# A change to a kernel

A Trainium2 kernel in raw Bass. Each change is traced through the code before it is run; then its result is given, and at the end why.

## The inputs

From the reference program:

~~~python
D_MODEL = 1024
BATCH = 1
SEQ = 4096
DEPTH = 1
N_MEM = 256
D_MIX = D_MODEL
D_GLA = D_MIX // 2
GLA_HEADS = 4
GLA_DK = (D_GLA // 2) // GLA_HEADS
GLA_DV = D_GLA // GLA_HEADS
GLA_RANK = 16
GLA_NORMALIZER = 16.0
CHUNK = 64
D_POOL = D_MIX // 4
POOL_WINDOWS = (2, 4, 8, 16)
POOL_GROUP = D_POOL // len(POOL_WINDOWS)
D_MEM = D_MIX - D_GLA - D_POOL
MEM_HEADS = 4
MEM_DH = D_MEM // MEM_HEADS
EPS = 1e-6
SPLIT_SIZES = (
    GLA_HEADS * GLA_DK,
    GLA_HEADS * GLA_DK,
    D_GLA,
    GLA_RANK,
    D_GLA,
    D_POOL,
    D_POOL,
    D_MEM,
    D_MEM,
)
D_IN = int(sum(SPLIT_SIZES))
SPLIT_IDX = [int(i) for i in np.cumsum(SPLIT_SIZES)[:-1]]
kernel_name = "hybrid_gla_pool_memxattn_block"
_drawn_inputs = setup_inputs
def setup_inputs(seed: int = 0) -> dict:
    key = jax.random.key(seed)
    ks = jax.random.split(key, 14)
    f = jnp.float32
    return {
        "x": jax.random.normal(ks[0], (BATCH, SEQ, D_MODEL), f),
        "mem": jax.random.normal(ks[1], (BATCH, N_MEM, D_MODEL), f),
        "norm_g": 1.0 + 0.02 * jax.random.normal(ks[2], (D_MODEL,), f),
        "w_in": jax.random.normal(ks[3], (D_MODEL, D_IN), f) * D_MODEL ** -0.5,
        "w_gk_up": jax.random.normal(ks[4], (GLA_RANK, GLA_HEADS * GLA_DK), f) * GLA_RANK ** -0.5,
        "b_gk": 0.01 * jax.random.normal(ks[5], (GLA_HEADS * GLA_DK,), f),
        "gla_norm_g": 1.0 + 0.02 * jax.random.normal(ks[6], (GLA_DV,), f),
        "pool_w": jax.random.normal(ks[7], (len(POOL_WINDOWS), POOL_GROUP, POOL_GROUP), f) * POOL_GROUP ** -0.5,
        "pool_scale": 1.0 + 0.02 * jax.random.normal(ks[8], (D_POOL,), f),
        "mem_norm_g": 1.0 + 0.02 * jax.random.normal(ks[9], (D_MODEL,), f),
        "w_mem_kv": jax.random.normal(ks[10], (D_MODEL, 2 * D_MEM), f) * D_MODEL ** -0.5,
        "w_out": jax.random.normal(ks[11], (D_MIX, D_MODEL), f) * D_MIX ** -0.5,
        "final_g": 1.0 + 0.02 * jax.random.normal(ks[12], (D_MODEL,), f),
    }
def setup_inputs(seed=0):
    import zlib
    import numpy as np
    out = dict(_drawn_inputs(seed))
    spreads = {}
    factors = {'norm_g': 3.26,
     'b_gk': 52.401,
     'gla_norm_g': 194.51,
     'pool_scale': 110.64,
     'mem_norm_g': 63.144,
     'final_g': 24.219}
    for name, (base, spread) in spreads.items():
        noise = np.random.default_rng([zlib.crc32(name.encode()), seed]).standard_normal(out[name].shape)
        drawn = base * np.exp(spread * noise) if base else spread * noise
        out[name] = __import__('jax').numpy.asarray(drawn.astype(out[name].dtype))
    for name, factor in factors.items():
        out[name] = (out[name] * factor).astype(out[name].dtype)
    return out
~~~

## The kernel

This version passes the check below. Parts that the changes do not touch are left out, as marked.

~~~python
from contextlib import ExitStack
import numpy as np
import concourse.bass as bass
from concourse import mybir
ALU = mybir.AluOpType
ACT = mybir.ActivationFunctionType
AX = mybir.AxisListType
F32 = mybir.dt.float32
F16 = mybir.dt.float16
I32 = mybir.dt.int32
BF16 = mybir.dt.bfloat16
RMAX = bass.bass_isa.ReduceOp.absmax
P = 128
D = 1024
KT = D // P
TB = 256
NT = TB // P
CHUNK = 64
NC = TB // CHUNK
HEADS = 4
DK = 64
DV = 128
RANK = 16
NPAIR = HEADS // 2
NMEM = 256
MT = NMEM // P
HALO = 16
EPS = 1e-6
NORMALIZER = 16.0
QSCALE = DK ** -0.5
MSCALE = 64 ** -0.5
CQ, CK, CV, CG, CU, CGP, CGM, CQM, CLR = 0, 256, 512, 1024, 1536, 1792, 2048, 2304, 2560
DIN = CLR + RANK
WIDE = CLR
TOP = 14
EXP_MASK = 0x7F800000
SCALE_FIELD = float((127 + TOP + 127) << 23)
INV_FIELD = float(-(TOP << 23))
TINY = 2.0 ** -100
XBITS = 10
QBITS = 5 + XBITS + 5 + TOP + 1 - 15
MEM_AFTER = 5
EXP_LN = "natural_log_exp_and_others"
O_X, O_XN, O_MIX, O_T, O_U, O_QB = 0, 8192, 16384, 24576, 33024, 35200
O_KD, O_KE, O_V, O_WO, O_GATE = 39296, 41344, 43392, 47488, 80256
O_MHL, O_KAB, O_ST, O_S, O_Y, O_QM, O_END = 88448, 96640, 100736, 104832, 109952, 114048, 116096
O_TAIL = DIN * KT * 4
def hybrid_block(nc, xt, x, memt, w_in, w_ut, w_gk_up, vecs, pool_w, counts, w_mem, w_out, final_g, out):
    NB = xt.shape[0]
    ctx = ExitStack()
    with ctx:
        def sb(name, shape, dt):
            return ctx.enter_context(nc.sbuf_tensor(name, shape, dt))
        def sem(name):
            return ctx.enter_context(nc.semaphore(name))
        whl = sb("whl", [P, 2, KT, WIDE], F16)
        wlr = sb("wlr", [P, KT, 2 * RANK], F16)
        arena = sb("arena", [P, O_END // 4], F32)
        ident = sb("ident", [P, P], F32)
        ident16 = sb("ident16", [P, P], F16)
        ones = sb("ones", [P, P], F32)
# ... lines 62 to 69 left out
        eps = sb("eps", [P, 2], F32)
# ... lines 71 to 76 left out
        wmx = sb("wmx", [P, 2, KT], F32)
        small = sb("small", [P, 16], F32)
        ysum, yr, mmax = small[:, 0:2], small[:, 2:4], small[:, 4:8]
        kvmax = small[:, 8:12]
        idle = small[:, 12:15]
        g_in, g_mem, b_gk, g_out = vec[:, 0:8], vec[:, 8:16], vec[:, 16:18], vec[:, 18:26]
        def view(off, shape, dt):
            size = int(np.prod(shape)) * (2 if dt in (F16, BF16) else 4)
            ap = arena[:, off // 4:(off + size) // 4]
            if dt != F32:
                ap = ap.bitcast(dt)
            if len(shape) == 2:
                ap = ap.rearrange("p (a b) -> p a b", b=shape[1])
            if len(shape) == 3:
                ap = ap.rearrange("p (a b c) -> p a b c", b=shape[1], c=shape[2])
            if len(shape) == 4:
                ap = ap.rearrange("p (a b c d) -> p a b c d", b=shape[1], c=shape[2], d=shape[3])
            return ap
        xb = view(O_X, [KT, TB], F32)
        xn = view(O_XN, [2, KT, TB], F16)
        mixed = view(O_MIX, [KT, TB], F32)
        sq = view(O_MIX, [KT, TB], F32)
# ... lines 99 to 114 left out
        wo = view(O_WO, [2, KT, D], F16)
# ... lines 116 to 120 left out
        S = view(O_S, [NC + 1, NPAIR, P], F32)
        yb = view(O_Y, [D], F32)
        qst = view(O_QM, [NPAIR, 2, TB], F16)
        wraw = view(0, [KT, DIN], F32)
        woraw = view(O_TAIL, [KT, D], F32)
        memb = view(O_TAIL, [KT, NMEM], F32)
        wmraw = view(O_TAIL + 8192, [KT, 512], F32)
        wflat = whl[:, :, :, :].rearrange("p a b c -> p (a b c)").bitcast(F32)
        wut = wflat[:, 0:2048].rearrange("p (a b) -> p a b", a=2)
# ... lines 130 to 132 left out
        bank = [ctx.enter_context(nc.psum_tensor(f"bank{i}", [P, 512], F32)) for i in range(8)]
# ... lines 134 to 136 left out
        def col(n):
            return sca[:, n:n + 1]
        s_w, i_w, s_o, i_o, s_m, i_m, sc_in, sc_q, sc_out = (col(n) for n in range(9))
# ... lines 140 to 142 left out
        gs = sca[:, 12:20]
        e_tmp = col(20)
        m_tmp = col(21)
        d_vec, d_mem, d_wut, d_wout, d_x, d_res, d_store = (
            sem(n) for n in ("d_vec", "d_mem", "d_wut", "d_wout", "d_x", "d_res", "d_store"))
# ... lines 148 to 152 left out
        max_in, max_all, hi_w, lo_w, hi_v, lo_v, hi_k, lo_k, hi_o, lo_o, scaled = (
            sem(n) for n in ("max_in", "max_all", "hi_w", "lo_w", "hi_v", "lo_v", "hi_k", "lo_k", "hi_o", "lo_o",
                             "scaled"))
        low_rank, qm_hi, qm_lo = (sem(n) for n in ("low_rank", "qm_hi", "qm_lo"))
        pe_lr, pe_q, pe_k, pe_logit, pe_v, pe_p2, pe_out, pe_ket, pe_sc, pe_ms, pe_st, pe_rb, pe_pt, pe_o, pe_msq, pe_pv = (
            sem(n) for n in ("pe_lr", "pe_q", "pe_k", "pe_logit", "pe_v", "pe_p2", "pe_out", "pe_ket", "pe_sc",
                             "pe_ms", "pe_st", "pe_rb", "pe_pt", "pe_o", "pe_msq", "pe_pv"))
        lr_out, abs_ok, expabs, softplus, eb_ok, enb_ok, ebl_ok, v_out, p2_out, y_sq, y_ln, y_r, x_sq = (
            sem(n) for n in ("lr_out", "abs_ok", "expabs", "softplus", "eb_ok", "enb_ok", "ebl_ok", "v_out",
                             "p2_out", "y_sq", "y_ln", "y_r", "x_sq"))
        ket_out, p_exp, p_hi, rb_ln, rb_ok, x_hi, o_sq, o_ln, o_r, m_hi = (
            sem(n) for n in ("ket_out", "p_exp", "p_hi", "rb_ln", "rb_ok", "x_hi", "o_sq", "o_ln", "o_r", "m_hi"))
# ... lines 165 to 167 left out
        sT_ok, max_ok, nmax_ok, rs_ok, pn_ok, s_ok, pt_out, xn_ok, og_ok, mix_g, mix_m, mix_p, mmax_ok, m_sc, m_lo = (
            sem(n) for n in ("sT_ok", "max_ok", "nmax_ok", "rs_ok", "pn_ok", "s_ok", "pt_out", "xn_ok", "og_ok",
                             "mix_g", "mix_m", "mix_p", "mmax_ok", "m_sc", "m_lo"))
        w_sum, halo_ok, sq_add, p_lo, x_lo, m_all, s_carry = (
            sem(n) for n in ("w_sum", "halo_ok", "sq_add", "p_lo", "x_lo", "m_all", "s_carry"))
        block = ctx.enter_context(nc.Block())
        def wait_split(eng, k):
            eng.wait_ge(hi_w, k + 1)
            eng.wait_ge(lo_w, k + 1)
        def run_blocks(eng, step, tail):
            step(0, True, False)
            with eng.Fori(1, NB - 1) as i:
                step(i, False, False)
            step(NB - 1, False, True)
            tail(NB)
        @block.sync
        def _(sp):
# ... lines 185 to 187 left out
            sp.dma_start(up2[RANK:2 * RANK, :], w_gk_up).then_inc(d_vec, 16)
            sp.dma_start(fg[:, :], final_g.partition_broadcast(P)).then_inc(d_vec, 16)
            sp.dma_start(memb, memt).then_inc(d_mem, 16)
            sp.dma_start(wmraw, w_mem).then_inc(d_mem, 16)
            sp.dma_start(wut, w_ut).then_inc(d_wut, 16)
            sp.wait_ge(cleared, 1)
            for g in range(4):
                h = g % 2
                sp.dma_start(pwb[64 * h:64 * h + 64, g // 2, 64 * h:64 * h + 64], pool_w[g]).then_inc(d_wut, 16)
            for k in range(KT):
                sp.dma_start(wraw[:, k, 0:CU], w_in[:, k, 0:CU]).then_inc(d_w[k], 16)
                sp.dma_start(wraw[:, k, CGP:DIN], w_in[:, k, CU:DIN - 256]).then_inc(d_w[k], 16)
            sp.wait_ge(memk_done, 1)
            sp.wait_ge(memv_done, 1)
            sp.dma_start(woraw, w_out).then_inc(d_wout, 16)
            wait_split(sp, 0)
            sp.dma_start(xb, xt[0]).then_inc(d_x, 16)
            def outputs(j, t):
                rows = bass.ds(j * TB + t * P, P)
                if isinstance(j, int) and j == 0 and t == 0:
                    sp.wait_ge(lo_o, KT)
                    sp.wait_ge(hi_o, KT)
                else:
                    sp.wait_ge(d_store, (j * NT + t) * 16)
                sp.dma_start(yb, x[rows, :]).then_inc(d_res, 16)
                sp.wait_ge(y_ok, j * NT + t + 1)
                sp.dma_start(out[rows, :], yb).then_inc(d_store, 16)
            def step(i, first, last):
                if not last:
                    sp.wait_ge(x_hi, 2 * (i + 1))
                    sp.wait_ge(x_lo, 2 * (i + 1))
                    sp.dma_start(xb, xt[i + 1] if first else xt[bass.ds(i + 1, 1)].rearrange(
                        "a p k t -> (a p) k t")).then_inc(d_x, 16)
                if not first:
                    for t in range(NT):
                        outputs(i - 1, t)
            def tail(n):
                for t in range(NT):
                    outputs(n - 1, t)
                sp.wait_ge(d_store, 16 * NT * n)
            run_blocks(sp, step, tail)
        @block.tensor
        def _(pe):
# ... lines 231 to 249 left out
            mm.then_inc(memv_done, 1)
            def rms_sum(n):
                pe.wait_ge(sq_add, 3 * (n + 1))
                nc.tensor.matmul(bank[3][:, 0:TB], ones[:, :], sq[:, 0, :], start=True, stop=True).then_inc(pe_rb, 1)
            rms_sum(0)
            def split(ap, tiles, parts):
                last = (tiles - 1, 2)
                for k in range(tiles):
                    for n, (a, b) in enumerate(((0, 0), (0, 1), (1, 0))):
                        lhs, rhs = parts(k, a, b)
                        mm = nc.tensor.matmul(ap, lhs, rhs, start=k == 0 and n == 0, stop=(k, n) == last)
                return mm
            def features(b, c0):
                for j in range(2):
                    c = c0 + j * P
                    mm = split(bank[b][:, j * TB:(j + 1) * TB], KT,
                               lambda k, p, r, c=c: (whl[:, p, k, c:c + P], xn[:, r, k, :]))
                return mm
            def out_proj(j, n):
                t, h = n // 2, n % 2
                if n == 0:
                    pe.wait_ge(m_hi, j + 1)
                    pe.wait_ge(m_lo, j + 1)
                if n >= 2:
                    pe.wait_ge(y_add, 4 * j + n + 3)
                split(bank[h][:, :], KT, lambda k, p, r: (mhl[:, p, k, t * P:(t + 1) * P],
                                                          wo[:, r, k, h * 512:(h + 1) * 512])).then_inc(pe_out, 1)
            def bank_free(i, first, b):
                if first:
                    return
                pe.wait_ge(y_add, 4 * i - 1 + b)
            def step(i, first, last):
                if first:
                    wait_split(pe, KT - 1)
                    pe.wait_ge(low_rank, 3)
                    pe.wait_ge(lo_v, 1)
                    pe.wait_ge(lo_k, 4)
                pe.wait_ge(x_hi, 2 * (i + 1))
                pe.wait_ge(x_lo, 2 * (i + 1))
                bank_free(i, first, 0)
                for r in range(2):
                    for k in range(KT):
                        mm = nc.tensor.matmul(bank[0][0:2 * RANK, 0:TB], wlr[:, k, :], xn[:, r, k, :],
                                              start=r == 0 and k == 0, stop=r == 1 and k == KT - 1)
                mm.then_inc(pe_lr, 1)
                bank_free(i, first, 1)
                features(1, CQ).then_inc(pe_q, 1)
                pe.wait_ge(rb_ok, i + 1)
                pe.wait_ge(lr_out, i + 1)
                for j in range(2):
# ... lines 300 to 302 left out
                if not first:
                    pe.wait_ge(mix_m, i)
                features(2, CK).then_inc(pe_k, 1)
                for t in range(NT):
                    if t == 1:
# ... lines 308 to 340 left out
                def mem_scores(n):
                    t, p, b = n // NPAIR, n % NPAIR, 2 + n % 2
                    if n < 2:
                        pe.wait_ge(p2_out, 5 * (i + 1))
                        pe.wait_ge(qm_lo, 2 * (i + 1))
                    else:
                        pe.wait_ge(p_exp, 4 * i + n - 1)
                    for h in range(2):
                        for r in range(2):
                            mm = nc.tensor.matmul(bank[b][:, h * NMEM:(h + 1) * NMEM], qst[:, p, h, t * P:(t + 1) * P],
                                                  kst[:, p, h, r, :], start=r == 0, stop=r == 1)
                    mm.then_inc(pe_ms, 1)
                def states(t, b):
                    for h in range(HEADS):
                        mm = nc.tensor.matmul(bank[b][:, h * DV:(h + 1) * DV], kab[:, t * HEADS + h, :, :],
                                              v[:, t, h * DV:(h + 1) * DV], start=True, stop=True)
                    mm.then_inc(pe_st, 1)
                def turn_p(n, b):
                    pe.wait_ge(p_hi, 4 * i + n + 1)
                    pe.wait_ge(p_lo, 4 * i + n + 1)
                    for h in range(2):
                        for m in range(MT):
                            for r in range(2):
                                j = (h * MT + m) * 2 + r
                                mm = nc.tensor.transpose(b16[b][:, j * P:(j + 1) * P],
                                                         phl[n % 2][:, r, h, m * P:(m + 1) * P], ident16[:, :])
                    mm.then_inc(pe_pt, 1)
# ... lines 368 to 380 left out
                def head_ms(p):
                    pe.wait_ge(o_sq, 2 * i + p + 1)
                    nc.tensor.matmul(bank[6 + p][:, :], ones[:, :], osq[p], start=True,
                                     stop=True).then_inc(pe_msq, 1)
                def quarter(n):
                    if not first:
                        if n < 2:
                            pe.wait_ge(p2_out, 5 * i + 3 + n)
                        out_proj(i - 1, n)
# ... lines 390 to 434 left out
            def tail(n):
                for b in range(4):
                    if b < 2:
                        bank_free(n, False, b)
                    out_proj(n - 1, b)
            run_blocks(pe, step, tail)
        @block.scalar
        def _(act):
# ... lines 443 to 450 left out
            act.wait_ge(built, 3)
            nc.scalar.activation(rmem, bank[0][:, 0:NMEM], ACT.Ln, bias=eps[:, 0:1], scale=1.0 / D).then_inc(mem_ln, 1)
            act.wait_ge(mem_ln, 1)
            nc.scalar.activation(rmem, rmem, ACT.Exp, scale=-0.5).then_inc(mem_r, 1)
            act.wait_ge(memk_done, 1)
            act.wait_ge(memv_done, 1)
            act.wait_ge(scaled, 1)
            nc.scalar.activation(vm[:, 0, :, :], vraw, ACT.Copy, scale=s_v).then_inc(hi_v, 1)
            for h in range(2):
                r = slice(64 * h, 64 * h + 64)
                for half in range(2):
                    nc.scalar.activation(kst[64 * half:64 * half + 64, :, h, 0, :], kraw[r, :, :], ACT.Copy,
                                         scale=s_k[r, :]).then_inc(hi_k, 1)
            act.wait_ge(scaled, 2)
            def hi_tile(k):
                nc.scalar.activation(whl[:, 0, k, :], wraw[:, k, 0:WIDE], ACT.Copy, scale=gs[:, k:k + 1]).then_inc(hi_w, 1)
            def squares(n):
                act.wait_ge(d_x, 16 * (n + 1))
                nc.scalar.activation(sq, xb, ACT.Square).then_inc(x_sq, 1)
            def rstd(n):
                act.wait_ge(pe_rb, n + 1)
                nc.scalar.activation(sq[:, 1, :], bank[3][:, 0:TB], ACT.Ln, bias=eps[:, 0:1],
                                     scale=1.0 / D).then_inc(rb_ln, 1)
                act.wait_ge(rb_ln, n + 1)
                nc.scalar.activation(sq[:, 1, :], sq[:, 1, :], ACT.Exp, bias=eps[:, 1:2],
                                     scale=-0.5).then_inc(rb_ok, 1)
            def x_parts(n):
                act.wait_ge(xn_ok, n + 1)
                if not isinstance(n, int) or n:
                    act.wait_ge(pe_pv, n)
                for h in range(2):
                    k = slice(h * KT // 2, (h + 1) * KT // 2)
                    nc.scalar.activation(xn[:, 0, k, :], xb[:, k, :], ACT.Copy).then_inc(x_hi, 1)
            for k in range(5):
                hi_tile(k)
            wait_split(act, 2)
            act.wait_ge(low_rank, 3)
            squares(0)
            for k in range(5, KT):
                hi_tile(k)
            rstd(0)
            x_parts(0)
            def mixed_hi(n):
                act.wait_ge(m_sc, n + 1)
                if isinstance(n, int) and n == NB - 1:
                    act.wait_ge(pe_out, 4 * n)
                nc.scalar.activation(mhl[:, 0, :, :], mixed, ACT.Copy, scale=s_m).then_inc(m_hi, 1)
            def norm_y(j, t):
                act.wait_ge(y_add, 4 * (j + 1) + 2 * t + 2)
                act.wait_ge(pe_ms, 4 * (j + 1))
                nc.scalar.activation(junk, yb, ACT.Square, accum_out=ysum[:, 0:1]).then_inc(y_sq, 1)
                act.wait_ge(y_sq, 2 * j + t + 1)
                nc.scalar.activation(yr[:, 1:2], ysum[:, 0:1], ACT.Ln, bias=eps[:, 0:1],
                                     scale=1.0 / D).then_inc(y_ln, 1)
                act.wait_ge(y_ln, 2 * j + t + 1)
                nc.scalar.activation(yr[:, 0:1], yr[:, 1:2], ACT.Exp, scale=-0.5).then_inc(y_r, 1)
            def step(i, first, last):
                act.wait_ge(pe_lr, i + 1)
                if not first:
                    act.wait_ge(mix_g, 2 * i)
                nc.scalar.activation(lrs[0:2 * RANK, :], bank[0][0:2 * RANK, 0:TB], ACT.Copy,
                                     scale=sc_in[0:2 * RANK, :]).then_inc(lr_out, 1)
                act.wait_ge(z_ok, 2 * (i + 1))
                nc.scalar.activation(ta, tm, ACT.Abs).then_inc(abs_ok, 1)
                act.wait_ge(abs_ok, i + 1)
                nc.scalar.activation(ta, ta, ACT.Exp, scale=-1.0).then_inc(expabs, 1)
                act.wait_ge(expabs, i + 1)
                nc.scalar.activation(ta, ta, ACT.Ln, bias=1.0).then_inc(softplus, 1)
                act.wait_ge(b_ok, 2 * (i + 1))
                nc.scalar.activation(te, tb, ACT.Exp, scale=1.0 / NORMALIZER).then_inc(eb_ok, 1)
                nc.scalar.activation(ta, tb, ACT.Exp, scale=-1.0 / NORMALIZER).then_inc(enb_ok, 1)
                act.wait_ge(bl_ok, i + 1)
                nc.scalar.activation(tm, tm, ACT.Exp, scale=1.0 / NORMALIZER).then_inc(ebl_ok, 1)
                if first:
                    act.wait_ge(scaled, 3)
                    for k in range(KT):
                        nc.scalar.activation(wo[:, 0, k, :], woraw[:, k, :], ACT.Copy,
                                             scale=g_out[:, k:k + 1]).then_inc(hi_o, 1)
                for t in range(NT):
                    act.wait_ge(pe_v, 2 * i + t + 1)
                    nc.scalar.activation(v[:, t, :], bank[t][:, :], ACT.Copy, scale=sc_in).then_inc(v_out, 1)
                    if t == 0 and not first:
                        mixed_hi(i - 1)
                if first:
                    act.wait_ge(lo_o, KT)
                    act.wait_ge(hi_o, KT)
                def silu(n, b, g):
                    act.wait_ge(pe_p2, 6 * i + n)
                    nc.scalar.activation(gate[:, g:g + 2, :], bank[b][:, :].rearrange("p (a t) -> p a t", a=2),
                                         ACT.Silu, scale=sc_in).then_inc(p2_out, 1)
                silu(1, 2, 0)
                silu(2, 3, 2)
                act.wait_ge(pe_p2, 6 * i + 3)
                act.wait_ge(halo_ok, i + 1)
                nc.scalar.activation(ub[:, :, HALO:], bank[0][:, :].rearrange("p (a t) -> p a t", a=2), ACT.Copy,
                                     scale=sc_in).then_inc(p2_out, 1)
                silu(4, 1, 4)
                silu(5, 2, 6)
# ... lines 549 to 580 left out
                def p_hi_of(n):
                    act.wait_ge(pn_ok, 4 * i + n + 1)
                    if n >= 2:
                        act.wait_ge(pe_pt, 4 * i + n - 1)
                    nc.scalar.activation(phl[n % 2][:, 0, :, :], pr[n % 2], ACT.Copy).then_inc(p_hi, 1)
# ... lines 586 to 611 left out
            def tail(n):
                mixed_hi(n - 1)
                norm_y(n - 1, 0)
                norm_y(n - 1, 1)
            run_blocks(act, step, tail)
        @block.vector
        def _(dve):
# ... lines 619 to 623 left out
            def after(ins):
                steps[0] += 1
                ins.then_inc(max_in, 1)
                dve.wait_ge(max_in, steps[0])
            def exponents(src, s, inv, m_tmp=m_tmp, e_tmp=e_tmp):
                after(nc.vector.tensor_scalar(m_tmp, src, TINY, None, ALU.max))
                after(nc.vector.tensor_scalar(e_tmp.bitcast(I32), m_tmp.bitcast(I32), EXP_MASK, None, ALU.bitwise_and))
                nc.vector.tensor_scalar(s.bitcast(I32), e_tmp.bitcast(I32), -1.0, SCALE_FIELD, ALU.mult, ALU.add)
                after(nc.vector.tensor_scalar(inv.bitcast(I32), e_tmp.bitcast(I32), INV_FIELD, None, ALU.add))
            def normalise(n):
                dve.wait_ge(rb_ok, n + 1)
                r = sq[:, 1:2, :].broadcast_to([P, KT, TB])
                nc.vector.tensor_tensor(xb, xb, r, ALU.mult).then_inc(xn_ok, 1)
# ... lines 637 to 669 left out
            nc.vector.scalar_tensor_tensor(vm[:, 1, :, :], vraw, s_v, vm[:, 0, :, :], ALU.mult,
                                           ALU.subtract).then_inc(lo_v, 1)
            dve.wait_ge(hi_k, 4)
            for h in range(2):
                r = slice(64 * h, 64 * h + 64)
                for half in range(2):
                    nc.vector.scalar_tensor_tensor(kst[64 * half:64 * half + 64, :, h, 1, :], kraw[r, :, :], s_k[r, :],
                                                   kst[r, :, h, 0, :], ALU.mult, ALU.subtract).then_inc(lo_k, 1)
            dve.wait_ge(scaled, 2)
            for k in range(KT):
                dve.wait_ge(hi_w, k + 1)
                nc.vector.scalar_tensor_tensor(whl[:, 1, k, :], wraw[:, k, 0:WIDE], gs[:, k:k + 1],
                                               whl[:, 0, k, :], ALU.mult, ALU.subtract).then_inc(lo_w, 1)
                if k == KT - 2:
                    normalise(0)
            dve.wait_ge(d_wout, 16)
            for k in range(KT):
                a = nc.vector.tensor_reduce(wmx[:, 1, k:k + 1], woraw[:, k, :], AX.X, ALU.max, apply_absolute_value=True)
            after(a)
            after(nc.vector.tensor_tensor(wmx[:, 1, :], wmx[:, 1, :], g_out, ALU.mult))
            nc.vector.tensor_reduce(mmax[:, 1:2], wmx[:, 1, :], AX.X, ALU.max,
                                    apply_absolute_value=True).then_inc(mmax_ok, 1)
            dve.wait_ge(max_all, 3)
            exponents(mmax[:, 2:3], s_o, i_o)
            after(nc.vector.tensor_scalar(g_out, g_out, s_o, None, ALU.mult))
            nc.vector.tensor_copy(mmax[:, 3:4], mmax[:, 2:3]).then_inc(scaled, 1)
            def mixed_lo(n):
                dve.wait_ge(m_all, n + 1)
                nc.vector.tensor_scalar(m_tmp, mmax[:, 2:3], TINY, None, ALU.max).then_inc(m_tiny, 1)
                dve.wait_ge(m_tiny, n + 1)
                nc.vector.tensor_scalar(e_tmp.bitcast(I32), m_tmp.bitcast(I32), EXP_MASK, None,
                                        ALU.bitwise_and).then_inc(m_exp, 1)
                dve.wait_ge(m_exp, n + 1)
                nc.vector.tensor_scalar(i_m.bitcast(I32), e_tmp.bitcast(I32), INV_FIELD, None,
                                        ALU.add).then_inc(m_inv, 1)
                nc.vector.tensor_scalar(s_m.bitcast(I32), e_tmp.bitcast(I32), -1.0, SCALE_FIELD, ALU.mult,
                                        ALU.add).then_inc(m_sc, 1)
                dve.wait_ge(m_inv, n + 1)
                nc.vector.tensor_scalar(sc_out, i_m, i_o, None, ALU.mult).then_inc(sc_ok, 1)
                dve.wait_ge(m_hi, n + 1)
                nc.vector.scalar_tensor_tensor(mhl[:, 1, :, :], mixed, s_m, mhl[:, 0, :, :], ALU.mult,
                                               ALU.subtract).then_inc(m_lo, 1)
            def add_rows(j, n):
                t, h = n // 2, n % 2
                if h == 0:
                    dve.wait_ge(d_res, 16 * (NT * j + t + 1))
                dve.wait_ge(sc_ok, j + 1)
                dve.wait_ge(pe_out, 4 * j + n + 1)
                c = slice(h * 512, (h + 1) * 512)
                nc.vector.scalar_tensor_tensor(yb[:, c], bank[h][:, :], sc_out, yb[:, c], ALU.mult,
                                               ALU.add).then_inc(y_add, 1)
            def norm_rows(j, t):
                dve.wait_ge(y_add, 4 * (j + 1) + 2 * t + 2)
                dve.wait_ge(y_r, NT * j + t + 1)
                nc.vector.scalar_tensor_tensor(yb, yb, yr[:, 0:1], fg[:, :], ALU.mult, ALU.mult).then_inc(y_ok, 1)
            for n in range(4):
                nc.vector.memset(nm[:, n:n + 1], 0.0).then_inc(y_add, 1)
            def step(i, first, last):
# ... lines 728 to 763 left out
                dve.wait_ge(ebl_ok, i + 1)
                nc.vector.scalar_tensor_tensor(ke, k3, sc_in, tm, ALU.mult, ALU.mult).then_inc(ke_ok, 1)
                if first:
                    for k in range(KT):
                        dve.wait_ge(hi_o, k + 1)
                        nc.vector.scalar_tensor_tensor(wo[:, 1, k, :], woraw[:, k, :], g_out[:, k:k + 1],
                                                       wo[:, 0, k, :], ALU.mult, ALU.subtract).then_inc(lo_o, 1)
                if not first:
                    mixed_lo(i - 1)
# ... lines 773 to 795 left out
                def masked(t):
                    if first:
                        dve.wait_ge(built, 3)
                        dve.wait_ge(cleared, 4)
                    dve.wait_ge(pe_sc, 2 * i + t + 1)
                    nc.vector.memset(idle[:, t:t + 1], 0.0)
                    nc.vector.copy_predicated(sT[:, t, :, :], mask, bank[6 + t][:, :].rearrange("p (a b) -> p a b", b=P)
                                              ).then_inc(sT_ok, 1)
                def mem_max(n):
                    dve.wait_ge(pe_ms, 4 * i + n + 1)
                    nc.vector.tensor_reduce(mx[:, 2 * n:2 * n + 2], bank[2 + n % 2][:, :].rearrange("p (h m) -> p h m", h=2),
                                            AX.X, ALU.max).then_inc(max_ok, 1)
                    dve.wait_ge(max_ok, 4 * i + n + 1)
                    nc.vector.tensor_scalar(nm[:, 2 * n:2 * n + 2], mx[:, 2 * n:2 * n + 2], sc_neg, None,
                                            ALU.mult).then_inc(nmax_ok, 1)
                def p_norm(n):
                    dve.wait_ge(p_exp, 4 * i + n + 1)
                    nc.vector.reciprocal(rsum[:, 2 * n:2 * n + 2], psum_p[:, 2 * n:2 * n + 2]).then_inc(rs_ok, 1)
                    dve.wait_ge(rs_ok, 4 * i + n + 1)
                    r = rsum[:, 2 * n:2 * n + 2].unsqueeze(2).broadcast_to([P, 2, NMEM])
                    nc.vector.tensor_tensor(pr[n % 2], pr[n % 2], r, ALU.mult).then_inc(pn_ok, 1)
# ... lines 817 to 830 left out
                def pt_copy(n, b):
                    t, p = n // NPAIR, n % NPAIR
                    dve.wait_ge(pe_pt, 4 * i + n + 1)
                    dve.wait_ge(pe_p2, 6 * (i + 1))
                    nc.vector.tensor_copy(pt[:, p, :, t * P:(t + 1) * P],
                                          b16[b].rearrange("p (a b) -> p a b", b=P)).then_inc(pt_out, 1)
                def head(p, b):
                    dve.wait_ge(o_r, 2 * i + p + 1)
                    nc.vector.tensor_tensor(osq[p], osq[p], gate[:, 2 * p:2 * p + 2, :], ALU.mult).then_inc(og_ok, 1)
                    dve.wait_ge(og_ok, 2 * i + p + 1)
                    nc.vector.tensor_tensor(mixed[:, 2 * p:2 * p + 2, :], bank[b][:, :].rearrange("p (a t) -> p a t", a=2),
                                            osq[p], ALU.mult).then_inc(mix_g, 1)
                def rows(n):
                    if not first:
                        add_rows(i - 1, n)
# ... lines 846 to 867 left out
                if not last:
                    normalise(i + 1)
                    dve.wait_ge(xn_ok, i + 2)
                rows(2)
                dve.wait_ge(p2_out, 5 * i + 5)
                dve.wait_ge(pooled, 4 * (i + 1))
                nc.vector.tensor_tensor(mixed[:, 4:6, :], ub[:, :, HALO:], gate[:, 4:6, :], ALU.mult).then_inc(mix_p, 1)
                dve.wait_ge(pe_pv, i + 1)
                nc.vector.scalar_tensor_tensor(mixed[:, 6:8, :], bank[2][:, :].rearrange("p (a t) -> p a t", a=2), i_v,
                                               gate[:, 6:8, :], ALU.mult, ALU.mult).then_inc(mix_m, 1)
                rows(3)
                head(0, 5)
                head(1, 4)
                dve.wait_ge(mix_p, i + 1)
                dve.wait_ge(mix_m, i + 1)
                dve.wait_ge(mix_g, 2 * (i + 1))
                nc.vector.tensor_reduce(mmax[:, 1:2], mixed, AX.XY, ALU.max,
                                        apply_absolute_value=True).then_inc(mmax_ok, 1)
                if not first:
                    norm_rows(i - 1, 1)
            def tail(n):
                mixed_lo(n - 1)
                for t in range(NT):
                    add_rows(n - 1, 2 * t)
                    add_rows(n - 1, 2 * t + 1)
                    norm_rows(n - 1, t)
# ... lines 894 to 896 left out
        def _(pool):
            nc.gpsimd.memset(ones[:, :], 1.0).then_inc(built, 1)
            nc.gpsimd.memset(eps[:, 0:1], EPS)
            nc.gpsimd.memset(eps[:, 1:2], float(np.log(2.0 ** XBITS)))
# ... lines 901 to 905 left out
            nc.gpsimd.affine_select(out=causal[:, :], in_=causal[:, :], compare_op=ALU.is_ge, fill=0.0, base=0,
                                    pattern=[[1, P]], channel_multiplier=-1).then_inc(ident_ok, 1)
            pool.wait_ge(ident_ok, 4)
            nc.gpsimd.memset(causal[0:64, 64:128], 0.0).then_inc(built, 1)
            nc.gpsimd.tensor_copy(ident16[:, :], ident[:, :]).then_inc(built, 1)
            def fold_rows(buf, n0, signal):
                for n, half in enumerate((4, 2, 1)):
                    if n:
                        pool.wait_ge(signal, n0 + n)
                    nc.gpsimd.tensor_tensor(buf[:, 0:half, :], buf[:, 0:half, :], buf[:, half:2 * half, :],
                                            ALU.add).then_inc(signal, 1)
            def x_lo_of(n):
                for h in range(2):
                    k = slice(h * KT // 2, (h + 1) * KT // 2)
                    pool.wait_ge(x_hi, 2 * n + h + 1)
                    nc.gpsimd.tensor_tensor(xn[:, 1, k, :], xb[:, k, :], xn[:, 0, k, :],
                                            ALU.subtract).then_inc(x_lo, 1)
            pool.wait_ge(mem_sq, 1)
            fold_rows(msq, 0, mem_sum)
            for n in range(3):
                pool.wait_ge(mmax_ok, n + 1)
                m, c = (kvmax, 2) if n == 0 else (mmax, 1)
                nc.gpsimd.partition_all_reduce(m[:, 2:2 + c], m[:, 2 - c:2], P, RMAX).then_inc(max_all, 1)
                if n == 1:
                    pool.wait_ge(scaled, 2)
                    lr = wraw[:, :, CLR:DIN]
                    nc.gpsimd.tensor_tensor(lr, lr, gs.unsqueeze(2).broadcast_to([P, KT, RANK]),
                                            ALU.mult).then_inc(low_rank, 1)
                    pool.wait_ge(low_rank, 1)
                    nc.gpsimd.tensor_copy(wlr[:, :, 0:RANK], lr).then_inc(low_rank, 1)
                    pool.wait_ge(low_rank, 2)
                    nc.gpsimd.tensor_tensor(wlr[:, :, RANK:], lr, wlr[:, :, 0:RANK], ALU.subtract).then_inc(low_rank, 1)
                    pool.wait_ge(x_sq, 1)
                    fold_rows(sq, 0, sq_add)
                    x_lo_of(0)
            wait_split(pool, KT - 1)
            nc.gpsimd.memset(ub[:, :, 0:HALO], 0.0).then_inc(halo_ok, 1)
            nc.gpsimd.memset(qb, 0.0).then_inc(cleared, 1)
            pool.wait_ge(hi_o, KT)
            pool.wait_ge(lo_o, KT)
            nc.gpsimd.memset(kab, 0.0).then_inc(cleared, 1)
            nc.gpsimd.memset(sT, 0.0).then_inc(cleared, 1)
            nc.gpsimd.memset(S[:, 0, :, :], 0.0).then_inc(s_carry, 1)
            def p_lo_of(i, n):
                pool.wait_ge(p_hi, 4 * i + n + 1)
                nc.gpsimd.tensor_tensor(phl[n % 2][:, 1, :, :], pr[n % 2], phl[n % 2][:, 0, :, :],
                                        ALU.subtract).then_inc(p_lo, 1)
            def step(i, first, last):
                L = HALO + TB
                pool.wait_ge(p2_out, 5 * i + 3)
                pool.wait_ge(ke_ok, i + 1)
                pool.wait_ge(q_ok, 2 * (i + 1))
                nc.gpsimd.tensor_tensor(s2[:, :, 1:L], ub[:, :, 1:L], ub[:, :, 0:L - 1], ALU.add).then_inc(w_sum, 1)
                pool.wait_ge(w_sum, 4 * i + 1)
                nc.gpsimd.tensor_tensor(s4[:, :, 3:L], s2[:, :, 3:L], s2[:, :, 1:L - 2], ALU.add).then_inc(w_sum, 1)
                nc.gpsimd.tensor_copy(ub[:, :, 0:HALO], ub[:, :, TB:TB + HALO]).then_inc(halo_ok, 1)
                pool.wait_ge(w_sum, 4 * i + 2)
                nc.gpsimd.tensor_tensor(s2[:, 1, 7:L], s4[:, 1, 7:L], s4[:, 1, 3:L - 4], ALU.add).then_inc(w_sum, 1)
                pool.wait_ge(w_sum, 4 * i + 3)
                nc.gpsimd.tensor_tensor(s4[:, 1, 15:L], s2[:, 1, 15:L], s2[:, 1, 7:L - 8], ALU.add).then_inc(w_sum, 1)
                if not last:
                    pool.wait_ge(x_sq, i + 2)
                    fold_rows(sq, 3 * (i + 1), sq_add)
                for n in range(4):
                    p_lo_of(i, n)
                if not last:
                    x_lo_of(i + 1)
                if not first:
                    pool.wait_ge(m_sc, i)
                pool.wait_ge(mmax_ok, i + 4)
                nc.gpsimd.tensor_tensor(idle[:, 2:3], eps[:, 0:1], eps[:, 1:2], ALU.add)
                nc.gpsimd.tensor_copy(S[:, 0, :, :], S[:, NC, :, :]).then_inc(s_carry, 1)
                nc.gpsimd.partition_all_reduce(mmax[:, 2:3], mmax[:, 1:2], P, RMAX).then_inc(m_all, 1)
            run_blocks(pool, step, lambda n: None)
def kernel(**inputs):
# ... lines 981 to 983 left out
    T = a["x"].shape[1]
    def tiled(w):
        return np.ascontiguousarray(w.reshape(-1, P, w.shape[1]).transpose(1, 0, 2))
    def column(g):
        return g.reshape(-1, P).T
    w = a["w_in"]
    sizes = (256, 256, 512, RANK, 512, 256, 256, 256, 256)
    q, k, v, lr, gg, u, gp, qm, gm = np.split(w, np.cumsum(sizes)[:-1], axis=1)
# ... lines 992 to 1012 left out
    args = [nc.dram_tensor(f"in_{n}", x.shape, mybir.dt.from_np(x.dtype), kind="ExternalInput").ap()
            for n, x in arrays.items()]
    out = nc.dram_tensor("out", (T, D), F32, kind="ExternalOutput").ap()
# ... lines 1016 to 1019 left out
~~~

## The check

Each version is built for the chip and then run in the instruction-level simulator with its race detector on. The run must end, and the outputs must be finite and agree with the reference within bounds. A version can fail by a data race, a semaphore race, a deadlock, NaN or inf, wrong values, a read of memory that it has not written, or a refusal by the build. The simulator fills memory that was never written with NaN and refuses most reads of bytes that still belong to an earlier tile.

## Change 1, to the kernel above

~~~diff
--- before.py
+++ after.py
@@ -123,6 +123,8 @@
         qst = view(O_QM, [NPAIR, 2, TB], F16)
         wraw = view(0, [KT, DIN], F32)
         woraw = view(O_TAIL, [KT, D], F32)
+        xb0 = view(O_TAIL, [KT, TB], F32)
+        sq0 = view(O_TAIL + 8192, [KT, TB], F32)
         memb = view(O_TAIL, [KT, NMEM], F32)
         wmraw = view(O_TAIL + 8192, [KT, 512], F32)
         wflat = whl[:, :, :, :].rearrange("p a b c -> p (a b c)").bitcast(F32)
@@ -199,9 +201,10 @@
                 sp.dma_start(wraw[:, k, CGP:DIN], w_in[:, k, CU:DIN - 256]).then_inc(d_w[k], 16)
             sp.wait_ge(memk_done, 1)
             sp.wait_ge(memv_done, 1)
+            sp.dma_start(xb0, xt[0]).then_inc(d_x, 16)
+            sp.wait_ge(x_hi, 2)
+            sp.wait_ge(x_lo, 2)
             sp.dma_start(woraw, w_out).then_inc(d_wout, 16)
-            wait_split(sp, 0)
-            sp.dma_start(xb, xt[0]).then_inc(d_x, 16)
             def outputs(j, t):
                 rows = bass.ds(j * TB + t * P, P)
                 if isinstance(j, int) and j == 0 and t == 0:
@@ -216,6 +219,8 @@
                 if not last:
                     sp.wait_ge(x_hi, 2 * (i + 1))
                     sp.wait_ge(x_lo, 2 * (i + 1))
+                    if first:
+                        wait_split(sp, 0)
                     sp.dma_start(xb, xt[i + 1] if first else xt[bass.ds(i + 1, 1)].rearrange(
                         "a p k t -> (a p) k t")).then_inc(d_x, 16)
                 if not first:
@@ -250,7 +255,8 @@
             mm.then_inc(memv_done, 1)
             def rms_sum(n):
                 pe.wait_ge(sq_add, 3 * (n + 1))
-                nc.tensor.matmul(bank[3][:, 0:TB], ones[:, :], sq[:, 0, :], start=True, stop=True).then_inc(pe_rb, 1)
+                squared = sq0 if isinstance(n, int) and n == 0 else sq
+                nc.tensor.matmul(bank[3][:, 0:TB], ones[:, :], squared[:, 0, :], start=True, stop=True).then_inc(pe_rb, 1)
             rms_sum(0)
             def split(ap, tiles, parts):
                 last = (tiles - 1, 2)
@@ -259,11 +265,14 @@
                         lhs, rhs = parts(k, a, b)
                         mm = nc.tensor.matmul(ap, lhs, rhs, start=k == 0 and n == 0, stop=(k, n) == last)
                 return mm
-            def features(b, c0):
+            def features(b, c0, arriving=False):
+                def parts(k, p, r, c):
+                    if arriving:
+                        wait_split(pe, k)
+                    return whl[:, p, k, c:c + P], xn[:, r, k, :]
                 for j in range(2):
-                    c = c0 + j * P
                     mm = split(bank[b][:, j * TB:(j + 1) * TB], KT,
-                               lambda k, p, r, c=c: (whl[:, p, k, c:c + P], xn[:, r, k, :]))
+                               lambda k, p, r, c=c0 + j * P: parts(k, p, r, c))
                 return mm
             def out_proj(j, n):
                 t, h = n // 2, n % 2
@@ -280,7 +289,6 @@
                 pe.wait_ge(y_add, 4 * i - 1 + b)
             def step(i, first, last):
                 if first:
-                    wait_split(pe, KT - 1)
                     pe.wait_ge(low_rank, 3)
                     pe.wait_ge(lo_v, 1)
                     pe.wait_ge(lo_k, 4)
@@ -293,7 +301,7 @@
                                               start=r == 0 and k == 0, stop=r == 1 and k == KT - 1)
                 mm.then_inc(pe_lr, 1)
                 bank_free(i, first, 1)
-                features(1, CQ).then_inc(pe_q, 1)
+                features(1, CQ, arriving=first).then_inc(pe_q, 1)
                 pe.wait_ge(rb_ok, i + 1)
                 pe.wait_ge(lr_out, i + 1)
                 for j in range(2):
@@ -461,35 +469,38 @@
                 for half in range(2):
                     nc.scalar.activation(kst[64 * half:64 * half + 64, :, h, 0, :], kraw[r, :, :], ACT.Copy,
                                          scale=s_k[r, :]).then_inc(hi_k, 1)
-            act.wait_ge(scaled, 2)
             def hi_tile(k):
                 nc.scalar.activation(whl[:, 0, k, :], wraw[:, k, 0:WIDE], ACT.Copy, scale=gs[:, k:k + 1]).then_inc(hi_w, 1)
             def squares(n):
                 act.wait_ge(d_x, 16 * (n + 1))
-                nc.scalar.activation(sq, xb, ACT.Square).then_inc(x_sq, 1)
+                a, b = (sq0, xb0) if isinstance(n, int) and n == 0 else (sq, xb)
+                nc.scalar.activation(a, b, ACT.Square).then_inc(x_sq, 1)
             def rstd(n):
                 act.wait_ge(pe_rb, n + 1)
-                nc.scalar.activation(sq[:, 1, :], bank[3][:, 0:TB], ACT.Ln, bias=eps[:, 0:1],
-                                     scale=1.0 / D).then_inc(rb_ln, 1)
+                r = (sq0 if isinstance(n, int) and n == 0 else sq)[:, 1, :]
+                nc.scalar.activation(r, bank[3][:, 0:TB], ACT.Ln, bias=eps[:, 0:1], scale=1.0 / D).then_inc(rb_ln, 1)
                 act.wait_ge(rb_ln, n + 1)
-                nc.scalar.activation(sq[:, 1, :], sq[:, 1, :], ACT.Exp, bias=eps[:, 1:2],
-                                     scale=-0.5).then_inc(rb_ok, 1)
+                nc.scalar.activation(r, r, ACT.Exp, bias=eps[:, 1:2], scale=-0.5).then_inc(rb_ok, 1)
             def x_parts(n):
                 act.wait_ge(xn_ok, n + 1)
                 if not isinstance(n, int) or n:
                     act.wait_ge(pe_pv, n)
+                    whole = xb
+                else:
+                    wait_split(act, 1)
+                    act.wait_ge(low_rank, 3)
+                    whole = xb0
                 for h in range(2):
                     k = slice(h * KT // 2, (h + 1) * KT // 2)
-                    nc.scalar.activation(xn[:, 0, k, :], xb[:, k, :], ACT.Copy).then_inc(x_hi, 1)
-            for k in range(5):
+                    nc.scalar.activation(xn[:, 0, k, :], whole[:, k, :], ACT.Copy).then_inc(x_hi, 1)
+            squares(0)
+            act.wait_ge(scaled, 2)
+            for k in range(KT):
                 hi_tile(k)
-            wait_split(act, 2)
-            act.wait_ge(low_rank, 3)
-            squares(0)
-            for k in range(5, KT):
-                hi_tile(k)
-            rstd(0)
-            x_parts(0)
+                if k == 1:
+                    rstd(0)
+                if k == 4:
+                    x_parts(0)
             def mixed_hi(n):
                 act.wait_ge(m_sc, n + 1)
                 if isinstance(n, int) and n == NB - 1:
@@ -521,17 +532,16 @@
                 nc.scalar.activation(ta, tb, ACT.Exp, scale=-1.0 / NORMALIZER).then_inc(enb_ok, 1)
                 act.wait_ge(bl_ok, i + 1)
                 nc.scalar.activation(tm, tm, ACT.Exp, scale=1.0 / NORMALIZER).then_inc(ebl_ok, 1)
-                if first:
-                    act.wait_ge(scaled, 3)
-                    for k in range(KT):
-                        nc.scalar.activation(wo[:, 0, k, :], woraw[:, k, :], ACT.Copy,
-                                             scale=g_out[:, k:k + 1]).then_inc(hi_o, 1)
                 for t in range(NT):
                     act.wait_ge(pe_v, 2 * i + t + 1)
                     nc.scalar.activation(v[:, t, :], bank[t][:, :], ACT.Copy, scale=sc_in).then_inc(v_out, 1)
                     if t == 0 and not first:
                         mixed_hi(i - 1)
                 if first:
+                    act.wait_ge(scaled, 3)
+                    for k in range(KT):
+                        nc.scalar.activation(wo[:, 0, k, :], woraw[:, k, :], ACT.Copy,
+                                             scale=g_out[:, k:k + 1]).then_inc(hi_o, 1)
                     act.wait_ge(lo_o, KT)
                     act.wait_ge(hi_o, KT)
                 def silu(n, b, g):
@@ -680,19 +690,6 @@
                 dve.wait_ge(hi_w, k + 1)
                 nc.vector.scalar_tensor_tensor(whl[:, 1, k, :], wraw[:, k, 0:WIDE], gs[:, k:k + 1],
                                                whl[:, 0, k, :], ALU.mult, ALU.subtract).then_inc(lo_w, 1)
-                if k == KT - 2:
-                    normalise(0)
-            dve.wait_ge(d_wout, 16)
-            for k in range(KT):
-                a = nc.vector.tensor_reduce(wmx[:, 1, k:k + 1], woraw[:, k, :], AX.X, ALU.max, apply_absolute_value=True)
-            after(a)
-            after(nc.vector.tensor_tensor(wmx[:, 1, :], wmx[:, 1, :], g_out, ALU.mult))
-            nc.vector.tensor_reduce(mmax[:, 1:2], wmx[:, 1, :], AX.X, ALU.max,
-                                    apply_absolute_value=True).then_inc(mmax_ok, 1)
-            dve.wait_ge(max_all, 3)
-            exponents(mmax[:, 2:3], s_o, i_o)
-            after(nc.vector.tensor_scalar(g_out, g_out, s_o, None, ALU.mult))
-            nc.vector.tensor_copy(mmax[:, 3:4], mmax[:, 2:3]).then_inc(scaled, 1)
             def mixed_lo(n):
                 dve.wait_ge(m_all, n + 1)
                 nc.vector.tensor_scalar(m_tmp, mmax[:, 2:3], TINY, None, ALU.max).then_inc(m_tiny, 1)
@@ -764,6 +761,17 @@
                 dve.wait_ge(ebl_ok, i + 1)
                 nc.vector.scalar_tensor_tensor(ke, k3, sc_in, tm, ALU.mult, ALU.mult).then_inc(ke_ok, 1)
                 if first:
+                    dve.wait_ge(d_wout, 16)
+                    for k in range(KT):
+                        a = nc.vector.tensor_reduce(wmx[:, 1, k:k + 1], woraw[:, k, :], AX.X, ALU.max, apply_absolute_value=True)
+                    after(a)
+                    after(nc.vector.tensor_tensor(wmx[:, 1, :], wmx[:, 1, :], g_out, ALU.mult))
+                    nc.vector.tensor_reduce(mmax[:, 1:2], wmx[:, 1, :], AX.X, ALU.max,
+                                            apply_absolute_value=True).then_inc(mmax_ok, 1)
+                    dve.wait_ge(max_all, 3)
+                    exponents(mmax[:, 2:3], s_o, i_o)
+                    after(nc.vector.tensor_scalar(g_out, g_out, s_o, None, ALU.mult))
+                    nc.vector.tensor_copy(mmax[:, 3:4], mmax[:, 2:3]).then_inc(scaled, 1)
                     for k in range(KT):
                         dve.wait_ge(hi_o, k + 1)
                         nc.vector.scalar_tensor_tensor(wo[:, 1, k, :], woraw[:, k, :], g_out[:, k:k + 1],
@@ -875,7 +883,8 @@
                 dve.wait_ge(pe_pv, i + 1)
                 nc.vector.scalar_tensor_tensor(mixed[:, 6:8, :], bank[2][:, :].rearrange("p (a t) -> p a t", a=2), i_v,
                                                gate[:, 6:8, :], ALU.mult, ALU.mult).then_inc(mix_m, 1)
-                rows(3)
+                if not last:
+                    rows(3)
                 head(0, 5)
                 head(1, 4)
                 dve.wait_ge(mix_p, i + 1)
@@ -883,6 +892,8 @@
                 dve.wait_ge(mix_g, 2 * (i + 1))
                 nc.vector.tensor_reduce(mmax[:, 1:2], mixed, AX.XY, ALU.max,
                                         apply_absolute_value=True).then_inc(mmax_ok, 1)
+                if last:
+                    rows(3)
                 if not first:
                     norm_rows(i - 1, 1)
             def tail(n):
@@ -915,32 +926,35 @@
                     nc.gpsimd.tensor_tensor(buf[:, 0:half, :], buf[:, 0:half, :], buf[:, half:2 * half, :],
                                             ALU.add).then_inc(signal, 1)
             def x_lo_of(n):
+                whole = xb0 if isinstance(n, int) and n == 0 else xb
                 for h in range(2):
                     k = slice(h * KT // 2, (h + 1) * KT // 2)
                     pool.wait_ge(x_hi, 2 * n + h + 1)
-                    nc.gpsimd.tensor_tensor(xn[:, 1, k, :], xb[:, k, :], xn[:, 0, k, :],
+                    nc.gpsimd.tensor_tensor(xn[:, 1, k, :], whole[:, k, :], xn[:, 0, k, :],
                                             ALU.subtract).then_inc(x_lo, 1)
             pool.wait_ge(mem_sq, 1)
             fold_rows(msq, 0, mem_sum)
-            for n in range(3):
-                pool.wait_ge(mmax_ok, n + 1)
-                m, c = (kvmax, 2) if n == 0 else (mmax, 1)
-                nc.gpsimd.partition_all_reduce(m[:, 2:2 + c], m[:, 2 - c:2], P, RMAX).then_inc(max_all, 1)
-                if n == 1:
-                    pool.wait_ge(scaled, 2)
-                    lr = wraw[:, :, CLR:DIN]
-                    nc.gpsimd.tensor_tensor(lr, lr, gs.unsqueeze(2).broadcast_to([P, KT, RANK]),
-                                            ALU.mult).then_inc(low_rank, 1)
-                    pool.wait_ge(low_rank, 1)
-                    nc.gpsimd.tensor_copy(wlr[:, :, 0:RANK], lr).then_inc(low_rank, 1)
-                    pool.wait_ge(low_rank, 2)
-                    nc.gpsimd.tensor_tensor(wlr[:, :, RANK:], lr, wlr[:, :, 0:RANK], ALU.subtract).then_inc(low_rank, 1)
-                    pool.wait_ge(x_sq, 1)
-                    fold_rows(sq, 0, sq_add)
-                    x_lo_of(0)
+            pool.wait_ge(mmax_ok, 1)
+            nc.gpsimd.partition_all_reduce(kvmax[:, 2:4], kvmax[:, 0:2], P, RMAX).then_inc(max_all, 1)
+            pool.wait_ge(mmax_ok, 2)
+            nc.gpsimd.partition_all_reduce(mmax[:, 2:3], mmax[:, 1:2], P, RMAX).then_inc(max_all, 1)
+            pool.wait_ge(x_sq, 1)
+            fold_rows(sq0, 0, sq_add)
+            pool.wait_ge(scaled, 2)
+            lr = wraw[:, :, CLR:DIN]
+            nc.gpsimd.tensor_tensor(lr, lr, gs.unsqueeze(2).broadcast_to([P, KT, RANK]), ALU.mult).then_inc(low_rank, 1)
+            pool.wait_ge(low_rank, 1)
+            nc.gpsimd.tensor_copy(wlr[:, :, 0:RANK], lr).then_inc(low_rank, 1)
+            pool.wait_ge(low_rank, 2)
+            nc.gpsimd.tensor_tensor(wlr[:, :, RANK:], lr, wlr[:, :, 0:RANK], ALU.subtract).then_inc(low_rank, 1)
+            pool.wait_ge(rb_ok, 1)
+            nc.gpsimd.tensor_tensor(xb0, xb0, sq0[:, 1:2, :].broadcast_to([P, KT, TB]), ALU.mult).then_inc(xn_ok, 1)
+            x_lo_of(0)
             wait_split(pool, KT - 1)
             nc.gpsimd.memset(ub[:, :, 0:HALO], 0.0).then_inc(halo_ok, 1)
             nc.gpsimd.memset(qb, 0.0).then_inc(cleared, 1)
+            pool.wait_ge(mmax_ok, 3)
+            nc.gpsimd.partition_all_reduce(mmax[:, 2:3], mmax[:, 1:2], P, RMAX).then_inc(max_all, 1)
             pool.wait_ge(hi_o, KT)
             pool.wait_ge(lo_o, KT)
             nc.gpsimd.memset(kab, 0.0).then_inc(cleared, 1)
~~~

### Trace

1. Hunks in order.
 - New views `xb0` at O_TAIL and `sq0` at O_TAIL+8192, 8192 bytes each.
 - sync: x block 0 is loaded into `xb0` before `woraw`. The wait on `hi_w`/`lo_w` tile 0 moves to the load of block 1.
 - PE: `rms_sum(0)` reads `sq0`. `features` can wait per tile. `wait_split(pe, KT - 1)` leaves the head of step 0.
 - ACT: `squares(0)` moves ahead of `scaled` 2, `rstd(0)` goes after tile 1, `x_parts(0)` after tile 4. The `hi_o` loop goes after `v_out`.
 - DVE: `normalise(0)` is removed and the `w_out` maximum moves into step 0. In the last trip `rows(3)` follows `mmax_ok`.
 - Pool: the loop of three is unrolled, it multiplies `xb0`, and the third all-reduce moves down.

2. Bytes. A `wraw` tile is 2576*4 = 10304 bytes, so `wraw` is 0..82432 and O_TAIL is 82432. `xb0` is 82432..90624 and `sq0` is 90624..98816. `woraw` ends at 115200, below O_END 116096. Both new views lie in `memb`/`wmraw`. sync loads `xb0` after `memk_done` and `memv_done`, the same waits that let `woraw` cover those bytes before. `squares(0)` follows through `d_x` 16.

3. Can `woraw` overwrite live `xb0`/`sq0`? sync waits `x_hi` 2 and `x_lo` 2. `x_lo` follows Pool's multiply through `x_hi` and `xn_ok`, and that multiply read `sq0` after `rb_ok` 1, hence after PE and ACT used it. Those two waits close it.

4. `xn` is 8192..16384: tile 0 (0..10304) and tile 1 (10304..20608). `x_parts(0)` has `wait_split(act, 1)`, so `hi_w` and `lo_w` are both 2, and `low_rank` 3 covers the CLR columns. The next x load writes 0..8192, only tile 0, behind `wait_split(sp, 0)`. Both are covered.

5. Start-up cycle? ACT: tiles 0 and 1, `rstd(0)` waits `pe_rb` 1, which needs `sq_add` 3, which needs Pool's `x_sq` 1 and `mmax_ok` 2. `mmax_ok` 2 comes from DVE lines left out, ahead of `scaled` 2. `x_parts(0)` after tile 4 needs `xn_ok` 1, which needs `low_rank` 2 and `rb_ok` 1; its own `low_rank` 3 is issued before that multiply. `lo_w` 2 needs only `hi_w` 2. Nothing printed closes a circle.

6. Does the earlier `rms_sum(0)` hit a live bank 3? The old chain went through `low_rank` 3 and `wait_split(act, 2)`; the new one goes through `x_sq` and `mmax_ok` 2. The banks of `kraw`, `vraw` and the pooled weights are in lines left out, so this stays open.

7. The removed wait on PE, `wait_split(pe, KT - 1)`, guarded more than PE's reads of `whl`. The new per-tile waits in `features(1, CQ, arriving=first)` cover those reads: k=0 waits 1, k=7 waits 8. The `wlr` matmul into bank 0 comes earlier and signals `pe_lr` behind only `low_rank` 3, `lo_v` 1, `lo_k` 4, `x_hi` 2 and `x_lo` 2. Of `lo_w`, that chain proves 2 tiles, through `wait_split(act, 1)`.

8. What does `pe_lr` release? ACT's step 0 begins `act.wait_ge(pe_lr, i + 1)` and then writes `lrs[0:2 * RANK, :]`. ACT has issued all eight `hi_tile`s by then, but DVE's `lo_w` for tiles 2..7 reads `wraw[:, k, 0:WIDE]`, and no wait of ACT covers those. Before the change, `pe_lr` implied `lo_w` 8.

9. Does `lrs` lie over `wraw`? Its declaration is left out. Two printed facts bear on it. For later blocks ACT waits `mix_g` 2*i before writing `lrs`, and `mix_g` marks DVE's last read of `osq` and `gate[0:4]`; a private buffer would need no such wait. The slice `0:2 * RANK` also fits a 128-partition arena view. In step 0 `lrs` is written while `woraw` (82432..115200) is live, so an arena view must lie below 82432, inside `wraw`. `xb`, `xn` and `mixed`/`sq` are taken at that point, so it would start at O_T = 24576 or higher, in tile 2 (20608..30912) or later. A 1024-byte row cannot fit into the 64 exempt CLR bytes of a tile.

10. Timing does not help. The engines run unsynchronised from each other, and by the Trainium skill's page on VectorE a two-tensor fp32 operation goes at one element a cycle, so a `lo_w` of 2560 elements takes about 2.7 µs. A `hi_tile` at 0.833 ns an element takes about 2.1 µs by the ScalarE page. DVE trails ACT, and after tile 7 the ACT queue comes straight to `lrs`. If the overlap holds, DVE's reads and ACT's write are unordered on every schedule.

11. The other step 0 writers. The z matmuls come after all of `features(1)`, so `ta`, `tb`, `v` and `wo` come after `lo_w` 8. Pool's `ub` and `qb` memsets keep `wait_split(pool, KT - 1)`. Only `lrs` is exposed.

12. Moved `w_out` work: DVE waits `d_wout`, raises `mmax_ok` 3, Pool gives `max_all` 3, DVE gives `scaled` 3, ACT gives `hi_o`, then DVE `lo_o`. Pool reaches the third reduce after `qb` is cleared, and ACT reaches the `hi_o` loop after `pe_v`. No printed line makes `pe_v` wait for `hi_o`.

13. Last trip: `rows(3)` after `mmax_ok`. `mmax_ok` does not depend on the `y_add` of `rows(3)`, and `norm_rows(i - 1, 1)` still follows `rows(3)`. Tail waits on `y_add` come later still.

14. `xn_ok` now has Pool as its first incrementer and DVE after it. DVE's first increment depends on block 1's `rb_ok`, after Pool's. Operands: Pool touches only SBUF, and its broadcast of `sq0` mirrors the old DVE one.

15. Weighing: the strongest fault is the lost `lo_w` 8 ahead of the `lrs` write, which rests on the inferred place of `lrs`. Bank 3 in step 6 is a weaker second. The forecast is a data race between ACT's `lrs` write and DVE's reads of `wraw` for the low halves.

Verdict before the run: it fails with a data race (chance of passing: 36 in 100).

### Result

The version failed with a data race.

~~~text
RaceCondition: Single-core race (core 0)
WRITE(arena) without proper synchronization with prior op READ(arena) which is DVE instruction #47, but this WRITE is only synchronized with DVE instructions through #44.
Prior Instruction I-2970 : DVE TensorScalarPtr wait:S[hi_w]>=5 out=[dt.float16@whl_set+30720:[[40960, 128], [1, 2560]]] in=[dt.float32@arena_set+10304:[[29024, 128], [1, 2560]], dt.float32@sca_set+16:[[34, 128], [1, 1]], dt.float16@whl_set+10240:[[40960, 128], [1, 2560]]] op0=AluOpType.mult reverse0=False op1=AluOpType.subtract reverse1=False apply_transpose=False is_tensor_scalar_addr=False is_scalar_tensor_tensor=True is_tensor_tensor_scan=False negate_second_output=False  update:S[lo_w]++1
Current Instruction I-2526 : ACT Activation wait:S[pe_lr]>=1 out=[dt.float32@arena_set+10336:[[29024, 32], [1, 256]]] in=[dt.float32@bank0_set:[[512, 32], [1, 256]], 0, dt.float32@sca_set+6:[[34, 32], [1, 1]], 0] func=ActivationFunctionType.Copy  update:S[lr_out]++1
~~~

## Trying a fix

Steps 7 to 9 found it. The write by ACT I-2526 to arena+10336, byte 41344 (O_KE), is `lrs`; it lies in `wraw` tile 4, which begins at element 10304. DVE I-2970, #47, reads that tile for `lo_w`; ACT is synchronised only to #44, tile 1, through `wait_split(act, 1)`.

~~~diff
--- before.py
+++ after.py
@@ -518,4 +518,6 @@
             def step(i, first, last):
                 act.wait_ge(pe_lr, i + 1)
+                if first:
+                    wait_split(act, KT - 1)
                 if not first:
                     act.wait_ge(mix_g, 2 * i)
~~~

In step 0 ACT now waits `hi_w` 8 and `lo_w` 8 before writing `lrs`, so every printed read of `wraw` by either engine is over. All eight `hi_tile` calls are already issued, and the DVE `lo_w` loop waits for nothing later from ACT, so no circle arises. PE keeps its per-tile waits. The main risk is a second fault in left-out lines, such as a count or bank dependent on the moved `hi_o` work. Chance of passing: 80 in 100.

The patched version passed the check.

The pass shows that the wait clears the race and brings no deadlock. It cures the fault with somewhat more order than `lrs` needs: the buffer lies in tile 4, so `wait_split(act, 4)` should cover it (not run). The patch gives up overlap of the `lrs` copy with `lo_w` of tiles 5 to 7, and keeps the per-tile waits on PE. The patched version was not run on a chip.

## Why change 1 failed

In the kernel before the change, `wait_split(pe, KT - 1)` stood ahead of the `wlr` matmul, so `pe_lr` implied `lo_w` 8 and ACT's `act.wait_ge(pe_lr, i + 1)` covered DVE's reads.

The rule comes from the message and from the Trainium skill's architecture overview: engines run unsynchronised and order only through semaphores. A chip could lose raw weights before the low half is formed, giving wrong `whl[:, 1, 4, :]` values on partitions 0..31 (not run).

The trace in hindsight. The forecast before the run was right, by the right cause. Steps 7 and 8 decided it, and both hold. Step 9 inferred the place of `lrs`, whose declaration is left out; the message settles it within the range inferred. One reason in step 9 is inexact: in step 0 no printed line still uses `mixed`/`sq` when `lrs` is written, since block 0's squares are now in `sq0`. `mixed` is live at that write only from the second trip on, where `mixed_hi(i - 1)` reads it later, and that still rules the place out. The bank 3 doubt of step 6 is in the patched version unchanged, and that version passed, so the checker found no conflict there. The same pass shows that nothing else was left exposed to the checker in the patched version. The added wait also stands ahead of ACT's later writes in step 0, so for those the pass does not by itself test step 11, which rests on the z matmuls following `features(1)`.

To carry over. When a start-up wait on one engine is split into later per-tile waits, list what the signals issued between the old and new places had implied for other engines, above all for a buffer laid over the staging memory that the old wait protected.
